# Ordering of the Pool engine's constant fills at the start of the forgetting-attention phase

A Trainium2 kernel in raw Bass, reviewed for correctness before it was run.

## The reference

~~~python
import math
import jax, jax.numpy as jnp
from jax import lax
import numpy as np
D_MODEL = 1024
BATCH = 1
SEQ = 2048
DEPTH = 1
CHUNK = 64
N_META = 16
PREFIX_LEN = 128
HEAD_DIM = 64
A_HEADS = 8
A_KV_HEADS = 2
A_GROUP = A_HEADS // A_KV_HEADS
WINDOW = 128
WINDOW_CHUNKS = WINDOW // CHUNK
B_HEADS = 8
Q_BLOCK = 128
D_MIX = (A_HEADS + B_HEADS) * HEAD_DIM
N_BUCKETS = 32
MAX_DISTANCE = 128
N_GROUPS = 4
EXPERTS_PER_GROUP = 8
N_EXPERTS = N_GROUPS * EXPERTS_PER_GROUP
TOP_K_IN_GROUP = 2
D_EXPERT = 512
MOE_BLOCK = 128
LN_EPS = 1e-5
DN_ALPHA = (2 * DEPTH) ** 0.25
DN_BETA = (8 * DEPTH) ** -0.25
N_IN = 2 * A_HEADS * 0 + A_HEADS * HEAD_DIM + 2 * A_KV_HEADS * HEAD_DIM + 3 * B_HEADS * HEAD_DIM + B_HEADS
kernel_name = "hybrid_swa_sink_fox_hmoe_block"
def layer_norm(x, g, b):
    xf = x.astype(jnp.float32)
    mu = jnp.mean(xf, -1, keepdims=True)
    var = jnp.mean(jnp.square(xf - mu), -1, keepdims=True)
    y = (xf - mu) * lax.rsqrt(var + LN_EPS)
    return (y * g.astype(jnp.float32) + b.astype(jnp.float32)).astype(x.dtype)
def t5_bucket(rel):
    half = N_BUCKETS // 2
    max_exact = half // 2
    n = jnp.abs(rel)
    nf = jnp.maximum(n, 1).astype(jnp.float32)
    large = max_exact + (jnp.log(nf / max_exact) / math.log(MAX_DISTANCE / max_exact)
                         * (half - max_exact)).astype(jnp.int32)
    large = jnp.minimum(large, half - 1)
    return jnp.where(rel > 0, half, 0) + jnp.where(n < max_exact, n, large)
def chunk_band(t):
    lead, ncp = t.shape[0], t.shape[1]
    meta = jnp.broadcast_to(t[:, :1, :N_META], (lead, ncp, N_META) + t.shape[3:])
    segs = [meta]
    for j in range(WINDOW_CHUNKS - 1, 0, -1):
        segs.append(jnp.concatenate([jnp.zeros_like(t[:, :j]), t[:, :-j]], axis=1))
    segs.append(t)
    return jnp.concatenate(segs, axis=2)
def to_padded(t):
    filler = jnp.zeros((t.shape[0], PREFIX_LEN - N_META) + t.shape[2:], t.dtype)
    return jnp.concatenate([t[:, :N_META], filler, t[:, N_META:]], axis=1)
def from_padded(t):
    return jnp.concatenate([t[:, :N_META], t[:, PREFIX_LEN:]], axis=1)
def sliding_sink_attention(q, k, v, sinks, rel_bias, pos, key_real):
    b, lp, _ = q.shape
    ncp = lp // CHUNK
    qc = q.reshape(b, ncp, CHUNK, A_KV_HEADS, A_GROUP, HEAD_DIM)
    kb = chunk_band(k.reshape(b, ncp, CHUNK, A_KV_HEADS, HEAD_DIM))
    vb = chunk_band(v.reshape(b, ncp, CHUNK, A_KV_HEADS, HEAD_DIM))
    kbl = kb.shape[2]
    s = jnp.einsum('bcqhgd,bckhd->bchgqk', qc, kb).astype(jnp.float32) * (HEAD_DIM ** -0.5)
    qpos = pos.reshape(ncp, CHUNK)
    kpos = chunk_band(qpos[None])[0]
    bucket = t5_bucket(kpos[:, None, :] - qpos[:, :, None])
    bias = rel_bias.astype(jnp.float32)[bucket]
    bias = bias.reshape(ncp, CHUNK, kbl, A_KV_HEADS, A_GROUP).transpose(0, 3, 4, 1, 2)
    kmask = chunk_band(key_real.reshape(1, ncp, CHUNK))[0].at[:, :N_META].set(True)
    s = jnp.where(kmask[None, :, None, None, None, :], s + bias[None], -jnp.inf)
    sink = jnp.broadcast_to(sinks.astype(jnp.float32).reshape(1, 1, A_KV_HEADS, A_GROUP, 1, 1),
                            s.shape[:-1] + (1,))
    p = jax.nn.softmax(jnp.concatenate([s, sink], axis=-1), axis=-1)[..., :-1]
    o = jnp.einsum('bchgqk,bckhd->bcqhgd', p.astype(v.dtype), vb)
    return o.reshape(b, lp, A_HEADS * HEAD_DIM)
def forgetting_attention(q, k, v, log_f, key_valid):
    b, lp, _ = q.shape
    q = q.reshape(b, lp, B_HEADS, HEAD_DIM)
    k = k.reshape(b, lp, B_HEADS, HEAD_DIM)
    v = v.reshape(b, lp, B_HEADS, HEAD_DIM)
    cum = jnp.swapaxes(jnp.cumsum(log_f, axis=1), 1, 2)
    idx = jnp.arange(lp)
    outs = []
    for i in range(lp // Q_BLOCK):
        lo, hi = i * Q_BLOCK, (i + 1) * Q_BLOCK
        s = jnp.einsum('bqhd,bkhd->bhqk', q[:, lo:hi], k[:, :hi]).astype(jnp.float32) * (HEAD_DIM ** -0.5)
        s = s + cum[:, :, lo:hi, None] - cum[:, :, None, :hi]
        mask = (idx[None, :hi] <= idx[lo:hi, None]) & key_valid[None, :hi]
        p = jax.nn.softmax(jnp.where(mask, s, -jnp.inf), axis=-1)
        outs.append(jnp.einsum('bhqk,bkhd->bqhd', p.astype(v.dtype), v[:, :hi]))
    return jnp.concatenate(outs, axis=1).reshape(b, lp, B_HEADS * HEAD_DIM)
def hierarchical_moe(h, w_rg, b_rg, w_re, b_re, w_e_gate, w_e_up, w_e_down):
    b, l, d = h.shape
    xt = h.reshape(-1, d)
    m = xt.shape[0]
    xf = xt.astype(jnp.float32)
    g_logits = xf @ w_rg.astype(jnp.float32) + b_rg.astype(jnp.float32)
    g_prob = jax.nn.softmax(g_logits, axis=-1)
    g_idx = jnp.argmax(g_logits, axis=-1)
    g_w = jnp.take_along_axis(g_prob, g_idx[:, None], axis=1)
    e_logits = (xf @ w_re.astype(jnp.float32) + b_re.astype(jnp.float32)).reshape(m, N_GROUPS, EXPERTS_PER_GROUP)
    e_sel = jnp.take_along_axis(e_logits, g_idx[:, None, None], axis=1)[:, 0]
    top_v, top_i = lax.top_k(e_sel, TOP_K_IN_GROUP)
    gate = jax.nn.softmax(top_v, axis=-1) * g_w
    expert = g_idx[:, None].astype(jnp.int32) * EXPERTS_PER_GROUP + top_i.astype(jnp.int32)
    n_assign = m * TOP_K_IN_GROUP
    flat_e = expert.reshape(-1)
    flat_tok = jnp.repeat(jnp.arange(m, dtype=jnp.int32), TOP_K_IN_GROUP)
    flat_g = gate.reshape(-1).astype(h.dtype)
    order = jnp.argsort(flat_e)
    se = flat_e[order]
    counts = jnp.bincount(flat_e, length=N_EXPERTS)
    padded = (counts + MOE_BLOCK - 1) // MOE_BLOCK * MOE_BLOCK
    start = jnp.cumsum(counts) - counts
    pend = jnp.cumsum(padded)
    pstart = pend - padded
    dest = pstart[se] + jnp.arange(n_assign, dtype=jnp.int32) - start[se]
    nb = (n_assign + N_EXPERTS * (MOE_BLOCK - 1) + MOE_BLOCK - 1) // MOE_BLOCK
    prows = nb * MOE_BLOCK
    row_tok = jnp.zeros((prows,), jnp.int32).at[dest].set(flat_tok[order])
    row_g = jnp.zeros((prows,), h.dtype).at[dest].set(flat_g[order])
    blk_e = jnp.minimum(jnp.searchsorted(pend, jnp.arange(nb, dtype=jnp.int32) * MOE_BLOCK, side='right'),
                        N_EXPERTS - 1)
    xs = xt[row_tok].reshape(nb, MOE_BLOCK, d)
    def expert_block(args):
        xb, e = args
        hid = jax.nn.silu(xb @ w_e_gate[e]) * (xb @ w_e_up[e])
        return hid @ w_e_down[e]
    ys = lax.map(expert_block, (xs, blk_e))
    y = jnp.zeros_like(xt).at[row_tok].add(ys.reshape(prows, d) * row_g[:, None])
    return y.reshape(b, l, d)
def setup_inputs(seed: int = 0) -> dict:
    key = jax.random.key(seed)
    ks = jax.random.split(key, 24)
    f32 = jnp.float32
    def nrm(k, shape, scale):
        return jax.random.normal(k, shape, f32) * scale
    return {
        'x': nrm(ks[0], (BATCH, SEQ, D_MODEL), 1.0),
        'meta': nrm(ks[1], (N_META, D_MODEL), 1.0),
        'ln_in_g': 1.0 + nrm(ks[2], (D_MODEL,), 0.02),
        'ln_in_b': nrm(ks[3], (D_MODEL,), 0.02),
        'rel_bias': nrm(ks[4], (N_BUCKETS, A_HEADS), 0.5),
        'w_in': nrm(ks[5], (DEPTH, D_MODEL, N_IN), D_MODEL ** -0.5),
        'b_f': jnp.linspace(1.0, 6.0, B_HEADS, dtype=f32)[None, :] + nrm(ks[6], (DEPTH, B_HEADS), 0.1),
        'sinks': nrm(ks[7], (DEPTH, A_HEADS), 0.5),
        'w_o': nrm(ks[8], (DEPTH, D_MIX, D_MODEL), D_MIX ** -0.5 * DN_BETA),
        'ln1_g': 1.0 + nrm(ks[9], (DEPTH, D_MODEL), 0.02),
        'ln1_b': nrm(ks[10], (DEPTH, D_MODEL), 0.02),
        'w_rg': nrm(ks[11], (DEPTH, D_MODEL, N_GROUPS), D_MODEL ** -0.5),
        'b_rg': nrm(ks[12], (DEPTH, N_GROUPS), 0.01),
        'w_re': nrm(ks[13], (DEPTH, D_MODEL, N_EXPERTS), D_MODEL ** -0.5),
        'b_re': nrm(ks[14], (DEPTH, N_EXPERTS), 0.01),
        'w_e_gate': nrm(ks[15], (DEPTH, N_EXPERTS, D_MODEL, D_EXPERT), D_MODEL ** -0.5),
        'w_e_up': nrm(ks[16], (DEPTH, N_EXPERTS, D_MODEL, D_EXPERT), D_MODEL ** -0.5),
        'w_e_down': nrm(ks[17], (DEPTH, N_EXPERTS, D_EXPERT, D_MODEL), D_EXPERT ** -0.5 * DN_BETA),
        'ln2_g': 1.0 + nrm(ks[18], (DEPTH, D_MODEL), 0.02),
        'ln2_b': nrm(ks[19], (DEPTH, D_MODEL), 0.02),
    }
def reference(x, meta, ln_in_g, ln_in_b, rel_bias, w_in, b_f, sinks, w_o, ln1_g, ln1_b,
              w_rg, b_rg, w_re, b_re, w_e_gate, w_e_up, w_e_down, ln2_g, ln2_b):
    b, s, d = x.shape
    h = jnp.concatenate([jnp.broadcast_to(meta.astype(x.dtype)[None], (b, N_META, d)), x], axis=1)
    h = layer_norm(h, ln_in_g, ln_in_b)
    lp = PREFIX_LEN + s
    idx = jnp.arange(lp, dtype=jnp.int32)
    is_meta = idx < N_META
    is_real = idx >= PREFIX_LEN
    key_valid = is_meta | is_real
    pos = jnp.where(is_real, idx - (PREFIX_LEN - N_META), jnp.where(is_meta, idx, 0))
    sizes = [A_HEADS * HEAD_DIM, A_KV_HEADS * HEAD_DIM, A_KV_HEADS * HEAD_DIM,
             B_HEADS * HEAD_DIM, B_HEADS * HEAD_DIM, B_HEADS * HEAD_DIM, B_HEADS]
    splits = [int(c) for c in np.cumsum(sizes)[:-1]]
    for l in range(DEPTH):
        proj = h @ w_in[l]
        qa, ka, va, qb, kb, vb, fb = jnp.split(proj, splits, axis=-1)
        log_f = jax.nn.log_sigmoid(fb.astype(jnp.float32) + b_f[l].astype(jnp.float32))
        o_a = sliding_sink_attention(to_padded(qa), to_padded(ka), to_padded(va),
                                     sinks[l], rel_bias, pos, is_real)
        o_b = forgetting_attention(to_padded(qb), to_padded(kb), to_padded(vb),
                                   to_padded(log_f), key_valid)
        mix = from_padded(jnp.concatenate([o_a, o_b], axis=-1)) @ w_o[l]
        h = layer_norm(DN_ALPHA * h + mix, ln1_g[l], ln1_b[l])
        ffn = hierarchical_moe(h, w_rg[l], b_rg[l], w_re[l], b_re[l],
                               w_e_gate[l], w_e_up[l], w_e_down[l])
        h = layer_norm(DN_ALPHA * h + ffn, ln2_g[l], ln2_b[l])
    return h[:, N_META:]
_drawn_inputs = setup_inputs
def setup_inputs(seed=0):
    import zlib
    import numpy as np
    out = dict(_drawn_inputs(seed))
    spreads = {}
    factors = {'meta': 8.022,
     'sinks': 64.0,
     'b_rg': 7.108,
     'b_re': 19.711,
     'ln2_g': 8.469,
     'ln2_b': 8.271}
    for name, (base, spread) in spreads.items():
        noise = np.random.default_rng([zlib.crc32(name.encode()), seed]).standard_normal(out[name].shape)
        drawn = base * np.exp(spread * noise) if base else spread * noise
        out[name] = __import__('jax').numpy.asarray(drawn.astype(out[name].dtype))
    for name, factor in factors.items():
        out[name] = (out[name] * factor).astype(out[name].dtype)
    return out
~~~

## The kernel before

This version failed with a data race:

~~~text
RaceCondition: Serialization hazard (Pool instruction with Q7 core 4 writing SBUF partitions 64-79 then Pool instruction with Q7 core 0 writing SBUF partitions 64-79): the earlier instruction is Pool instruction #131 and engine Pool is only synchronized with Pool instructions through #129 when the current instruction issues; two Q7 cores both reading, or both writing, the same 16 SBUF partitions at the same time can corrupt data and hang the Pool engine (seen on trn2 hardware). Make the Pool engine wait for the earlier instruction's completion before it issues the current one.
Earlier instruction:
I-4852 :  PL TensorScalarAffineSelect out=[dt.float32@fox_later_set:[[128, 128], [1, 128]]] in=[R[Pool_val_-243269632_4853], dt.float32@fox_later_set:[[128, 128], [1, 128]]] base=0 pattern=[[1, 128]] channel_multiplier=-1 compare_op=AluOpType.is_ge fill_value=nan  update:S[fox_future_ready]++1
Current instruction:
I-4855 :  PL Memset out=[dt.float32@fox_k_one_set+264192:[[4128, 2], [1, 4128]]] mode=Const constant=1065353216  update:S[fox_ones_ready]++1
~~~

Parts that the change does not touch are left out, as marked.

~~~python
from contextlib import ExitStack
import concourse.bass as bass
from concourse import mybir
ALU = mybir.AluOpType
ACT = mybir.ActivationFunctionType
AX = mybir.AxisListType
F32 = mybir.dt.float32
F32R = mybir.dt.float32r
I32 = mybir.dt.int32
U32 = mybir.dt.uint32
P = 128
D = 1024
KT = D // P
SEQ = 2048
META = 16
TOK = SEQ + META
TILES = SEQ // P
HD = 64
A_HEADS = 8
A_KV = 2
B_HEADS = 8
HEADS = A_HEADS + B_HEADS
CHUNK = 64
N_BUCKETS = 32
MAX_DISTANCE = 128
N_IN = (A_HEADS + 2 * A_KV + 3 * B_HEADS) * HD + B_HEADS
SCALE = HD ** -0.5
EPS = 1e-5
ALPHA = 2 ** 0.25
N_GROUPS = 4
PER_GROUP = 8
N_EXPERTS = N_GROUPS * PER_GROUP
D_EXPERT = 512
NEG = -1e30
SBT = 512
SBS = SEQ // SBT
CHUNKS = (N_IN - B_HEADS) // P
Q_CHUNKS = [0, 1, 2, 3, 6, 7, 8, 9]
K_CHUNKS = [4, 10, 11, 12, 13]
V_CHUNKS = [5, 14, 15, 16, 17]
QK_CHUNKS = sorted(Q_CHUNKS + K_CHUNKS)
GROUP_CHUNKS = 3
GROUPS = CHUNKS // GROUP_CHUNKS
# ... lines 44 to 47 left out
class Space:
# ... lines 49 to 52 left out
    def sb(self, name, shape, dt=F32):
        return self.ctx.enter_context(self.nc.sbuf_tensor(f"{self.phase}_{name}", shape, dt))
    def ps(self, name, shape, dt=F32):
        return self.ctx.enter_context(self.nc.psum_tensor(f"{self.phase}_{name}", shape, dt))
    def sem(self, name):
        self.cleared.append(self.nc.alloc_semaphore(name=f"{self.phase}_{name}"))
# ... lines 59 to 63 left out
    def pool_dma_sem(self, name):
        return self.sems.enter_context(self.nc.semaphore(f"{self.phase}_{name}"))
def row_broadcast(ap, parts):
    return bass.AP(ap.tensor, ap.offset, [[0, parts]] + [list(x) for x in ap.ap])
def phase_project(nc, sems, ident, t, gates):
    with ExitStack() as ctx:
# ... lines 70 to 84 left out
        GW = GROUP_CHUNKS * P
# ... lines 86 to 131 left out
        CPS = CHUNKS + 1
# ... lines 133 to 138 left out
        META_TILE = (0, 0, 0)
# ... lines 140 to 145 left out
        def _(sp):
# ... lines 147 to 152 left out
            def load_w(sb, g):
                G = GROUPS * sb + g
# ... lines 155 to 227 left out
        def _(act):
            def weights_high(sb, g):
                G = GROUPS * sb + g
# ... lines 231 to 303 left out
        def _(dve):
            def weights_low(sb, g):
                G = GROUPS * sb + g
# ... lines 307 to 447 left out
def phase_window(nc, sems, ident, t, gates):
    with ExitStack() as ctx:
        m = Space(nc, ctx, "win", sems)
        PREV = META + CHUNK
        SPAN = PREV + P
        R0 = SPAN - META + CHUNK - 65
        TAB = 320
        assert R0 == 191
        PAD = CHUNK - META
# ... lines 457 to 745 left out
                pe.wait_ge(q_split, n + 1)
                for h in range(A_HEADS):
                    kv = h // (A_HEADS // A_KV)
                    if h % 2 == 0:
                        wait(pe, biased, A_HEADS * (n - 1) + h + 2)
                    out = ps_s[h // 2][:, h % 2, 0:SPAN]
                    nc.tensor.matmul(out, q_two[:, slot, h], window_of(k_hi, kv, n), start=True, stop=False)
                    done = nc.tensor.matmul(out, q_two[:, slot, h], window_of(k_lo, kv, n), start=False, stop=True)
                    if h % 2:
                        done.then_inc(s_done, 1)
            def turn(n, slot, use, i):
                heads = range(4 * (i // 2), 4 * (i // 2) + 4)
                if i % 2 == 0:
                    pe.wait_ge(probs, A_HEADS * n + 2 * i + 4)
                wait(pe, pT_act if i % 2 else pT_dve, 2 * n + i // 2)
                for j, h in enumerate(heads):
                    out = ps_pT[:, i % 2, j * P:(j + 1) * P]
                    if i % 2 == 0:
                        done = nc.tensor.transpose(out[0:PREV], s[:, slot, h, 0:PREV], ident[:])
                    else:
                        done = nc.tensor.transpose(out, s[:, slot, h, PREV:SPAN], ident[:])
                done.then_inc(p_turned, 1)
            def values(n, slot, use, kv):
                if kv == 0:
                    pe.wait_ge(v_in[slot], 48 * (use + 1))
                wait(pe, o_ready, 2 * n - 1 + kv)
                pe.wait_ge(pT_dve, 2 * n + kv + 1)
                pe.wait_ge(pT_act, 2 * n + kv + 1)
                cols = slice(kv * HD, (kv + 1) * HD)
                nc.tensor.matmul(ps_o[kv][0:HD], v_prev[0:PREV, slot, cols], pT[0:PREV, 2 * kv], start=True, stop=False)
                nc.tensor.matmul(ps_o[kv][0:HD], v_cur[:, slot, cols], pT[:, 2 * kv + 1], start=False, stop=True
                                 ).then_inc(pv_used, 1)
            def turn_back(n, slot, use):
                for kv in range(A_KV):
                    pe.wait_ge(oT_out, 2 * n + kv + 1)
                    for j in range(4):
                        done = nc.tensor.transpose(ps_o[kv][:, j * P:(j + 1) * P], oT[:, kv, j * P:(j + 1) * P], ident[:])
                    done.then_inc(o_turned, 1)
            def attend(n, slot, use):
                turn(n, slot, use, 0)
                turn(n, slot, use, 1)
                turn(n, slot, use, 2)
                values(n, slot, use, 0)
                turn(n, slot, use, 3)
                values(n, slot, use, 1)
            def body(n, slot, use):
                scores(n, slot, use)
                if not is_tile(n, 0):
                    if not is_tile(n, 1):
                        turn_back(*before(*before(n, slot, use)))
                    attend(*before(n, slot, use))
                if is_tile(n, TILES - 1):
                    turn_back(*before(n, slot, use))
                    attend(n, slot, use)
                    turn_back(n, slot, use)
            tiles(pe, body)
def row_chunks(i):
    keys = P * (i + 1) + META
    widths = [512] * (keys // 512) + [keys % 512]
    if keys % 512 == META and keys > 512:
        widths[-2:] = [512 - P, P + META]
    return [(sum(widths[:c]), width) for c, width in enumerate(widths)]
def key_blocks(g):
    first = 4 * g
    blocks = []
    for b in range(first + 5):
        skip = max(0, P * b - META - SBT * g)
        keys = META if b == first + 4 else P
        masked = 0 if b < first else min(P, SBT - skip) - (META if b == first else 0)
        blocks.append((b, keys, skip, SBT - skip, masked))
    return blocks
def phase_forget(nc, sems, ident, t):
    with ExitStack() as ctx:
        m = Space(nc, ctx, "fox", sems)
        GROUPS4 = TILES // 4
        UNITS = B_HEADS * GROUPS4
        BLOCKS = TILES + 1
        DIAG = P + META
        AUG = HD + 2
        MASK = -2.0 ** 100
        R_BANKS, T_BANKS = 2, 3
        P_SLOTS = 4
        LAG = 3
        units = [(h, g) for h in range(B_HEADS) for g in range(GROUPS4)]
        rows, blocks, rows_before, blocks_before = [], [], [0], [0]
        for n, (h, g) in enumerate(units):
            rows += [(n, j, c, key, width) for j in range(4)
                     for c, (key, width) in enumerate(row_chunks(4 * g + j))]
            blocks += [(n, *block) for block in key_blocks(g)]
            rows_before.append(len(rows))
            blocks_before.append(len(blocks))
        k_raw = m.sb("k_raw", [P, TOK])
        q_raw = m.sb("q_raw", [P, SEQ])
        v_raw = m.sb("v_raw", [P, BLOCKS, HD])
        k_two = m.sb("k_two", [P, 2, TOK], F32R)
        k_one = m.sb("k_one", [AUG, 2, TOK], F32R)
        q_two = m.sb("q_two", [P, 2, SEQ], F32R)
        q_low = m.sb("q_low", [P, 2, SEQ], F32R)
        v_hi = m.sb("v_hi", [P, 2, BLOCKS, P], F32R)
        v_lo = m.sb("v_lo", [P, 2, BLOCKS, HD], F32R)
        ncum = m.sb("ncum", [P, 2, TOK])
        cum_rows = m.sb("cum_rows", [B_HEADS, TOK])
        ncumT = m.sb("ncumT", [P, BLOCKS, B_HEADS])
        future = m.sb("future", [P, DIAG])
        future_r = m.sb("future_r", [P, DIAG], F32R)
        later = m.sb("later", [P, P])
        later_r = m.sb("later_r", [P, P], F32R)
        ident_r = m.sb("ident_r", [P, P], F32R)
        mx = [m.sb(f"mx{g}", [P, 4, g + 2]) for g in range(GROUPS4)]
        ntop = m.sb("ntop", [P, 2, 4])
        top_two = m.sb("top_two", [P, 2, 4, 2], F32R)
        p = m.sb("p", [P, P_SLOTS, SBT])
        p_hi = m.sb("p_hi", [P, P_SLOTS, SBT], F32R)
        p_lo = m.sb("p_lo", [P, P_SLOTS, SBT], F32R)
        inv = m.sb("inv", [HD, 2, SBT])
        o = m.sb("o", [HD, 2, SBT])
        ps_r = [m.ps(f"ps_r{i}", [P, 512]) for i in range(R_BANKS)]
        ps_t = [m.ps(f"ps_t{i}", [P, 512]) for i in range(T_BANKS)]
        ps_o = [m.ps(f"ps_o{i}", [P, 512]) for i in range(2)]
        ps_top = m.ps("ps_top", [P, 512])
        ones_ready = m.sem("ones_ready")
        future_ready = m.sem("future_ready")
        masks_ready = m.sem("masks_ready")
        lowest = m.sem("lowest")
        cum_rows_in = m.sem("cum_rows_in")
        cum_turned = m.sem("cum_turned")
        ncumT_ready = m.sem("ncumT_ready")
        cum_in = [m.sem(f"cum_in{i}") for i in range(2)]
        k_in = m.sem("k_in")
        q_in = m.sem("q_in")
        v_in = m.sem("v_in")
        k_high = m.sem("k_high")
        q_high = m.sem("q_high")
        v_high = m.sem("v_high")
        k_split = m.sem("k_split")
        q_split = m.sem("q_split")
        v_split = m.sem("v_split")
        rows_done = m.sem("rows_done")
        biased = m.sem("biased")
        maxed = m.sem("maxed")
        top_high = m.sem("top_high")
        top_split = m.sem("top_split")
        top_turned = m.sem("top_turned")
        top_ready = m.sem("top_ready")
        s_done = m.sem("s_done")
        probs = m.sem("probs")
        p_split = m.sem("p_split")
        pv_done = m.sem("pv_done")
        inverse = m.sem("inverse")
        o_ready = m.sem("o_ready")
        o_stored = [m.pool_dma_sem(f"o_stored{i}") for i in range(2)]
        block = ctx.enter_context(nc.Block())
        HALVES = [(0, TOK // 2), (TOK // 2, TOK)]
        def steps(turn_at):
            for n in range(-1, UNITS):
                events = []
                if n + 1 < UNITS:
                    ahead = range(rows_before[n + 1], rows_before[n + 2])
                    events += [(0.72 * (i + 0.5) / len(ahead), "scores", r) for i, r in enumerate(ahead)]
                    events.append((turn_at, "tops", n + 1))
                if n >= 0:
                    now = range(blocks_before[n], blocks_before[n + 1])
                    events += [((i + 0.5) / len(now), "block", k) for i, k in enumerate(now)]
                    head, g = units[n]
                    if g in (1, 2) and head + 1 < B_HEADS:
                        events += [((part + 0.5) / 4, "split", (head + 1, 4 * (g - 1) + part)) for part in range(4)]
                for _, what, which in sorted(events, key=lambda event: event[0]):
                    yield what, which
        @block.sync
        def _(sp):
            sp.dma_start(cum_rows[:], t["ncum"]).then_inc(cum_rows_in, 16)
            for h in range(B_HEADS):
                row = h * HD
                cols = slice(A_KV * HD + row, A_KV * HD + row + HD)
                wait(sp, k_split, 2 * h)
                for half in range(2):
                    sp.dma_start(k_raw[half * HD:half * HD + HD],
                                 t["kT"][A_KV * HD + row:A_KV * HD + row + HD, :]).then_inc(k_in, 16)
                wait(sp, q_split, 2 * h)
                for half in range(2):
                    sp.dma_start(q_raw[half * HD:half * HD + HD],
                                 t["qT"][A_HEADS * HD + row:A_HEADS * HD + row + HD, :]).then_inc(q_in, 16)
                if h >= 2:
                    sp.wait_ge(biased, rows_before[GROUPS4 * (h - 1)])
                sp.dma_start(ncum[:, h % 2], row_broadcast(t["ncum"][h], P)).then_inc(cum_in[h % 2], 16)
                if h == 0:
                    sp.wait_ge(ones_ready, 3)
                wait(sp, v_split, h)
                sp.dma_start(v_raw[:, 0:TILES], t["v"][0:SEQ, cols].rearrange("(b p) d -> p b d", p=P)
                             ).then_inc(v_in, 16)
                sp.dma_start(v_raw[0:META, TILES], t["v"][SEQ:TOK, cols]).then_inc(v_in, 16)
        @block.gpsimd
        def _(pool):
            nc.gpsimd.memset(future[:], 0.0).then_inc(future_ready, 1)
            nc.gpsimd.memset(later[:], 0.0).then_inc(future_ready, 1)
            pool.wait_ge(future_ready, 2)
            nc.gpsimd.affine_select(out=future[:], in_=future[:], compare_op=ALU.is_ge, fill=MASK, base=META,
                                    pattern=[[-1, DIAG]], channel_multiplier=1).then_inc(future_ready, 1)
            nc.gpsimd.affine_select(out=later[:], in_=later[:], compare_op=ALU.is_ge, fill=MASK, base=0,
                                    pattern=[[1, P]], channel_multiplier=-1).then_inc(future_ready, 1)
            nc.gpsimd.memset(k_one[HD:AUG].bitcast(F32), 1.0).then_inc(ones_ready, 1)
            nc.gpsimd.memset(v_raw[:, TILES], 0.0).then_inc(ones_ready, 1)
            nc.gpsimd.memset(v_hi[:, :, :, HD:P].bitcast(F32), 1.0).then_inc(ones_ready, 1)
            for n, (h, g) in enumerate(units):
                pool.wait_ge(o_ready, n + 1)
                pool.dma_start(t["oT"][h * HD:(h + 1) * HD, g * SBT:(g + 1) * SBT], o[:, n % 2]
                               ).then_inc(o_stored[n % 2], 16)
            for i in range(2):
                pool.wait_ge(o_stored[i], 16 * UNITS // 2)
        @block.scalar
        def _(act):
            def split_high(h, part):
                u = h % 2
                a, b = HALVES[part % 2]
                if part < 2:
                    act.wait_ge(k_in, 32 * (h + 1))
                    if h >= 2:
                        act.wait_ge(s_done, blocks_before[GROUPS4 * (h - 1)])
                    nc.scalar.activation(k_two[:, u, a:b], k_raw[:, a:b], ACT.Copy).then_inc(k_high, 1)
                elif part < 4:
                    nc.scalar.activation(k_one[0:HD, u, a:b], k_raw[0:HD, a:b], ACT.Copy).then_inc(k_high, 1)
                elif part < 6:
                    act.wait_ge(q_in, 32 * (h + 1))
                    a, b = (SEQ // 2 * (part % 2), SEQ // 2 * (part % 2 + 1))
                    nc.scalar.activation(q_two[:, u, a:b], q_raw[:, a:b], ACT.Copy).then_inc(q_high, 1)
                elif part == 6:
                    act.wait_ge(v_in, 32 * (h + 1))
                    if h >= 2:
                        act.wait_ge(pv_done, blocks_before[GROUPS4 * (h - 1)])
                    nc.scalar.activation(v_hi[:, u, :, 0:HD], v_raw[:], ACT.Copy).then_inc(v_high, 1)
            def copy_tops(n):
                h, g = units[n]
                act.wait_ge(top_turned, n + 1)
                nc.scalar.activation(q_low[HD:AUG, h % 2, g * SBT:(g + 1) * SBT], ps_top[0:2], ACT.Copy
                                     ).then_inc(top_ready, 1)
            def exponentials(k):
                n, b, keys, skip, width, masked = blocks[k]
                bank, slot, bias = ps_t[k % T_BANKS], k % P_SLOTS, ncumT[0:keys, b, units[n][0]:units[n][0] + 1]
                act.wait_ge(s_done, k + 1)
                wait(act, pv_done, k + 1 - P_SLOTS)
                nc.scalar.activation(p[0:keys, slot, 0:width], bank[0:keys, 0:width], ACT.Exp, bias=bias)
                nc.scalar.activation(p_hi[0:keys, slot, 0:width], bank[0:keys, 0:width], ACT.Exp, bias=bias
                                     ).then_inc(probs, 1)
            act.wait_ge(future_ready, 4)
            nc.scalar.activation(future_r[:], future[:], ACT.Copy).then_inc(masks_ready, 1)
            nc.scalar.activation(later_r[:], later[:], ACT.Copy).then_inc(masks_ready, 1)
            nc.scalar.activation(ident_r[:], ident[:], ACT.Copy).then_inc(masks_ready, 1)
            for part in range(7):
                split_high(0, part)
            act.wait_ge(cum_turned, 1)
            nc.scalar.activation(ncumT[:].rearrange("p b h -> p (b h)"), ps_top[:, 0:BLOCKS * B_HEADS], ACT.Copy
                                 ).then_inc(ncumT_ready, 1)
            act.wait_ge(ncumT_ready, 1)
            for what, which in steps(0.87):
                if what == "block":
                    exponentials(which)
                elif what == "tops":
                    copy_tops(which)
                elif what == "split":
                    split_high(*which)
        @block.vector
        def _(dve):
            def split_low(h, part):
                u = h % 2
                a, b = HALVES[part % 2]
                if part in (2, 3):
                    dve.wait_ge(k_high, 4 * h + part - 1)
                    nc.vector.tensor_tensor(k_two[HD:P, u, a:b], k_raw[HD:P, a:b], k_two[HD:P, u, a:b].bitcast(F32),
                                            ALU.subtract).then_inc(k_split, 1)
                elif part in (5, 6):
                    dve.wait_ge(q_high, 2 * h + part - 4)
                    a, b = (SEQ // 2 * (part - 5), SEQ // 2 * (part - 4))
                    nc.vector.tensor_tensor(q_low[0:HD, u, a:b], q_raw[0:HD, a:b], q_two[0:HD, u, a:b].bitcast(F32),
                                            ALU.subtract).then_inc(q_split, 1)
                elif part == 7:
                    dve.wait_ge(v_high, h + 1)
                    nc.vector.tensor_tensor(v_lo[:, u], v_raw[:], v_hi[:, u, :, 0:HD].bitcast(F32),
                                            ALU.subtract).then_inc(v_split, 1)
            def maxima(r):
                n, j, c, key, width = rows[r]
                h, g = units[n]
                if g == 0 and j == 0 and c == 0:
                    dve.wait_ge(cum_in[h % 2], 16 * (h // 2 + 1))
                dve.wait_ge(rows_done, r + 1)
                bank = ps_r[r % R_BANKS][:, 0:width]
                nc.vector.tensor_tensor_reduce(out=bank, in0=bank, in1=ncum[:, h % 2, key:key + width],
                                               scale=1.0, scalar=10 * MASK, op0=ALU.add, op1=ALU.max,
                                               accum_out=mx[g][:, j, c:c + 1]).then_inc(biased, 1)
            def tops(n):
                h, g = units[n]
                slot = n % 2
                dve.wait_ge(biased, rows_before[n + 1])
                nc.vector.tensor_reduce(ntop[:, slot], mx[g][:], AX.X, ALU.max, negate=True).then_inc(maxed, 1)
                dve.wait_ge(maxed, n + 1)
                wait(dve, top_turned, n - 1)
                nc.vector.tensor_copy(top_two[:, slot, :, 0], ntop[:, slot]).then_inc(top_high, 1)
                dve.wait_ge(top_high, n + 1)
                nc.vector.tensor_tensor(top_two[:, slot, :, 1], ntop[:, slot], top_two[:, slot, :, 0].bitcast(F32),
                                        ALU.subtract).then_inc(top_split, 1)
            def probabilities_low(k):
                n, b, keys, skip, width, masked = blocks[k]
                slot = k % P_SLOTS
                dve.wait_ge(probs, k + 1)
                nc.vector.tensor_tensor(p_lo[0:keys, slot, 0:width], p[0:keys, slot, 0:width],
                                        p_hi[0:keys, slot, 0:width].bitcast(F32), ALU.subtract).then_inc(p_split, 1)
            def divide(n):
                dve.wait_ge(pv_done, blocks_before[n + 1])
                wait(dve, o_ready, n - 1)
                nc.vector.reciprocal(inv[:, n % 2], ps_o[n % 2][HD:P]).then_inc(inverse, 1)
                dve.wait_ge(inverse, n + 1)
                wait(dve, o_stored[n % 2], 16 * (n // 2))
                nc.vector.tensor_tensor(o[:, n % 2], ps_o[n % 2][0:HD], inv[:, n % 2], ALU.mult).then_inc(o_ready, 1)
            for g in range(GROUPS4):
                nc.vector.memset(mx[g][:], 10 * MASK).then_inc(lowest, 1)
            for part in range(8):
                split_low(0, part)
            dve.wait_ge(lowest, GROUPS4)
            for what, which in steps(0.74):
                if what == "block":
                    n = blocks[which][0]
                    probabilities_low(which)
                    if n > 0 and which == blocks_before[n] + LAG:
                        divide(n - 1)
                elif what == "scores":
                    maxima(which)
                elif what == "tops":
                    tops(which)
                elif what == "split":
                    split_low(*which)
            divide(UNITS - 1)
        @block.tensor
        def _(pe):
            def scores(r):
                n, j, c, key, width = rows[r]
                h, g = units[n]
                i, u = 4 * g + j, h % 2
                if g == 0 and j == 0 and c == 0:
                    pe.wait_ge(k_split, 2 * (h + 1))
                    pe.wait_ge(k_high, 4 * (h + 1))
                    pe.wait_ge(q_split, 2 * (h + 1))
                wait(pe, biased, r + 1 - R_BANKS)
                out, queries, keys = ps_r[r % R_BANKS], slice(i * P, (i + 1) * P), slice(key, key + width)
                last = key + width == P * (i + 1) + META
                nc.tensor.matmul(out[:, 0:width], q_two[:, u, queries], k_two[:, u, keys], start=True, stop=False)
                done = nc.tensor.matmul(out[:, 0:width], q_low[0:HD, u, queries], k_one[0:HD, u, keys],
                                        start=False, stop=not last)
                if last:
                    done = nc.tensor.matmul(out[:, width - P:width], ident_r[:], future_r[:, META:DIAG],
                                            start=False, stop=True)
                done.then_inc(rows_done, 1)
            def turn_tops(n):
                pe.wait_ge(top_split, n + 1)
                wait(pe, top_ready, n)
                for j in range(4):
                    done = nc.tensor.transpose(ps_top[0:2, j * P:(j + 1) * P], top_two[:, n % 2, j].bitcast(F32), ident[:])
                done.then_inc(top_turned, 1)
            def block_scores(k):
                n, b, keys, skip, width, masked = blocks[k]
                h, g = units[n]
                u = h % 2
                wait(pe, probs, k + 1 - T_BANKS)
                out, key, queries = ps_t[k % T_BANKS], slice(b * P, b * P + keys), slice(g * SBT + skip, (g + 1) * SBT)
                nc.tensor.matmul(out[0:keys, 0:width], k_two[:, u, key], q_two[:, u, queries], start=True, stop=False)
                if b == 0:
                    pe.wait_ge(top_ready, n + 1)
                done = nc.tensor.matmul(out[0:keys, 0:width], k_one[:, u, key], q_low[0:AUG, u, queries],
                                        start=False, stop=not masked)
                if masked:
                    first = META if b == 4 * g else 0
                    done = nc.tensor.matmul(out[0:keys, 0:masked], ident_r[0:keys, 0:keys],
                                            later_r[0:keys, first:first + masked], start=False, stop=True)
                done.then_inc(s_done, 1)
            def values(k):
                n, b, keys, skip, width, masked = blocks[k]
                h, g = units[n]
                u, slot, out, last = h % 2, k % P_SLOTS, ps_o[n % 2], b == 4 * g + 4
                if b == 0:
                    pe.wait_ge(v_split, h + 1)
                    wait(pe, o_ready, n - 1)
                pe.wait_ge(p_split, k + 1)
                high, low = p_hi[0:keys, slot, 0:width], p_lo[0:keys, slot, 0:width]
                nc.tensor.matmul(out[:, skip:SBT], v_hi[0:keys, u, b], high, start=b == 0, stop=False)
                nc.tensor.matmul(out[:, skip:SBT], v_hi[0:keys, u, b], low, start=False, stop=last)
                nc.tensor.matmul(out[0:HD, skip:SBT], v_lo[0:keys, u, b], high, start=False, stop=last
                                 ).then_inc(pv_done, 1)
            pe.wait_ge(cum_rows_in, 16)
            for b in range(BLOCKS):
                keys = META if b == TILES else P
                done = nc.tensor.transpose(ps_top[0:keys, b * B_HEADS:(b + 1) * B_HEADS],
                                           cum_rows[:, b * P:b * P + keys], ident[0:B_HEADS, 0:B_HEADS])
            done.then_inc(cum_turned, 1)
            pe.wait_ge(ncumT_ready, 1)
            pe.wait_ge(masks_ready, 3)
            pe.wait_ge(ones_ready, 3)
            for what, which in steps(0.81):
                if what == "block":
                    block_scores(which)
                    if which >= LAG:
                        values(which - LAG)
                elif what == "scores":
                    scores(which)
                elif what == "tops":
# ... lines 1148 to 1150 left out
def phase_mix(nc, sems, ident, t, logits):
    with ExitStack() as ctx:
        m = Space(nc, ctx, "mix", sems)
        NR = N_GROUPS + N_EXPERTS
# ... lines 1155 to 1162 left out
        WK = A_HEADS * HD // P
# ... lines 1164 to 1370 left out
ROWS = 64
NOBODY = 4 * SEQ
LEAST_PAIRS = 2 * SEQ // P // 2
def phase_route(nc, sems, ident, t, logits, route):
    with ExitStack() as ctx:
        m = Space(nc, ctx, "route", sems)
        T, G, E, X = TILES, N_GROUPS, PER_GROUP, N_EXPERTS
# ... lines 1378 to 1560 left out
def phase_experts(nc, sems, ident, t, route):
    with ExitStack() as ctx:
        m = Space(nc, ctx, "moe", sems)
        DT = D_EXPERT // P
        RING = 4
# ... lines 1566 to 1613 left out
        GU_POOL = [2, 5]
        DN_POOL = [1]
        GU_DVE = [k for k in range(KT) if k not in GU_POOL]
        DN_DVE = [k for k in range(DT) if k not in DN_POOL]
        GU_STEP = len(GU_DVE) // len(GU_POOL)
        DN_STEP = len(DN_DVE) // len(DN_POOL)
# ... lines 1620 to 1984 left out
def hybrid_block_kernel(nc, t):
    with ExitStack() as ctx:
        for name, shape in (("h", (SEQ, D)), ("qT", (HEADS * HD, SEQ)), ("kT", ((A_KV + B_HEADS) * HD, TOK)),
# ... lines 1988 to 1990 left out
            t[name] = nc.dram_tensor(name, shape, F32, kind="Internal").ap()
        ident = ctx.enter_context(nc.sbuf_tensor("ident", [P, P], F32))
# ... lines 1993 to 2012 left out
_INS = ['x', 'meta', 'ln_in_g', 'ln_in_b', 'rel_bias', 'w_in', 'b_f', 'sinks', 'w_o', 'ln1_g', 'ln1_b',
        'w_rg', 'b_rg', 'w_re', 'b_re', 'w_e_gate', 'w_e_up', 'w_e_down', 'ln2_g', 'ln2_b']
def kernel(**inputs):
# ... lines 2016 to 2021 left out
    for name in _INS:
        a = _np.ascontiguousarray(inputs[name])
        arrays[f"in_{name}_dram"] = a
        t[name] = nc.dram_tensor(f"in_{name}_dram", a.shape, _mybir.dt.from_np(a.dtype), kind="ExternalInput").ap()
    t["out"] = nc.dram_tensor("out_0_dram", (1, SEQ, D), F32, kind="ExternalOutput").ap()
# ... lines 2027 to 2030 left out
~~~

## The change

The change orders the set-up work that the Pool engine does for the forgetting-attention phase. The two-row fill of ones in `k_one` starts at partition 64, so its Q7 core mapping differs from that of the 128-partition fills around it. Pool now waits for both `affine_select` masks before that fill, and for that fill before it goes on to `v_raw` and `v_hi`. The rest of the phase should run as it was written.

~~~diff
--- before.py
+++ after.py
@@ -942,9 +942,11 @@
             nc.gpsimd.affine_select(out=future[:], in_=future[:], compare_op=ALU.is_ge, fill=MASK, base=META,
                                     pattern=[[-1, DIAG]], channel_multiplier=1).then_inc(future_ready, 1)
             nc.gpsimd.affine_select(out=later[:], in_=later[:], compare_op=ALU.is_ge, fill=MASK, base=0,
                                     pattern=[[1, P]], channel_multiplier=-1).then_inc(future_ready, 1)
+            pool.wait_ge(future_ready, 4)
             nc.gpsimd.memset(k_one[HD:AUG].bitcast(F32), 1.0).then_inc(ones_ready, 1)
+            pool.wait_ge(ones_ready, 1)
             nc.gpsimd.memset(v_raw[:, TILES], 0.0).then_inc(ones_ready, 1)
             nc.gpsimd.memset(v_hi[:, :, :, HD:P].bitcast(F32), 1.0).then_inc(ones_ready, 1)
             for n, (h, g) in enumerate(units):
                 pool.wait_ge(o_ready, n + 1)
~~~

## The check

The check is the build for the chip, then a run in the instruction-level simulator with its race detector on. The run must end, and the outputs must be finite and agree with the reference within bounds. The ways it can end:

A. it passes
B. a data race: two accesses to the same memory (SBUF, PSUM or DRAM) that nothing orders, a PSUM bank conflict among them
C. a semaphore race: a wait that different increments can meet, or an increment or clear that is not ordered with a wait and can change what the wait sees
D. deadlock or hang: instructions wait on each other for ever, whether the build finds the cycle, the simulator stops, or the run times out
E. NaN or inf turns up in an output or on the way
F. wrong values: finite, but they differ from the reference by more than the check allows
G. a read of memory that was never written or still holds another tile's data, or an access out of bounds
H. the build refuses the kernel: no space, an operand or instruction that the hardware rules do not allow, or a check of the builder such as low-precision accumulation
I. the chip stops the program with an error

## The review, before the run

**The reported hazard.** `k_one[HD:AUG]` covers partitions 64-65 and is served by Q7 core 0. The neighbouring 128-partition instructions serve those partitions with core 4.
- `future_ready` gets two memset increments and two `affine_select` increments. `pool.wait_ge(future_ready, 4)` therefore needs all four.
- `pool.wait_ge(ones_ready, 1)` can only be met by the `k_one` memset, because the other two increments are issued after the wait.
- The `v_raw` and `v_hi` memsets both span 128 partitions, so each core keeps its own partitions.
- SP and PE wait for `ones_ready` 3, which is still the total. Neither new wait blocks on work that follows it.

The hazard is closed. The old run stopped at the start of this phase, so everything after that point is unproven.

**`k_raw`, the place that deserves the least trust.** Each head's `k_raw` has these readers:
- ACT parts 0 and 1 copy it to `k_two`, bringing `k_high` to 4h+1 and 4h+2.
- ACT parts 2 and 3 run `nc.scalar.activation(k_one[0:HD, u, a:b], k_raw[0:HD, a:b], ACT.Copy)`, bringing `k_high` to 4h+3 and 4h+4.
- DVE parts 2 and 3 subtract, after `dve.wait_ge(k_high, 4 * h + part - 1)`, which is 4h+1 and 4h+2. They raise `k_split`.

SP reloads the single-buffered `k_raw` behind `wait(sp, k_split, 2 * h)` alone. At h=1 that is `k_split` 2. It proves that both DVE subtractions of head 0 are done and, through them, `k_high` 2. It says nothing about `k_high` 3 and 4, the two `k_one` copies that read `k_raw[0:64]`.

SP's only other wait so far is `ones_ready`, which comes from Pool. The waits on `q_split` and `v_split` come after the `k_raw` loads in the iteration. The DMA that writes `k_raw[0:HD]` for head 1 is thus unordered with ACT's reads for head 0.

Later heads leave a gap too. DVE learns of part 2 through the `probs` waits between the split steps, but both engines place part 3 at 0.875 of the same unit. The second half's `k_one` copy stays uncovered. PE does wait for `k_high` 4(h+1), but SP has no matching wait. A detector that tracks how far each engine is synchronised, as the earlier message shows, should report this at the first reload.

**Checked and found safe**
- `q_raw`: `q_split` follows both ACT copies, since DVE waits for 2h+1 and 2h+2.
- `v_raw`: `v_split` follows `v_high`. The zero fill of block 16 precedes its DMA through `ones_ready` 3.
- `k_two`, `k_one`, `q_two`: for h>=2, ACT waits `s_done` through head h-2 before overwriting.
- `ncum`: the reload waits `biased` through head h-2.
- `p`, `p_hi`, `p_lo`: four slots, with ACT waiting `pv_done` k-3.
- PSUM: `ps_r` takes 2 banks, `ps_t` 3, `ps_o` 2 and `ps_top` 1, eight in all. Reuse is guarded by `biased`, `probs`, `o_ready` and `top_ready`.
- `mx`: `row_chunks` gives at most g+2 chunks, and unused entries hold 10*MASK.
- Masks: the `future_r` columns from META give q >= c. `later_r` with `first` = META handles the shifted first block.
- SBUF: about 174 KB per partition for this phase's tensors, which fits.

**Smaller doubts.** The `ncumT` copy reads `ps_top[:, 0:136]`, but block 16's transpose writes only partitions 0-15 of the last eight columns. The remaining values are never used as a bias, and earlier phases have probably written that bank. This copy also comes after ACT part 6, later than the `k_raw` reload is likely to be. The fp32 fills through `bitcast` write 1.0, which is exact.

Chances: A 7%, B 84%, C 1%, D 1%, E 2%, F 2%, G 1%, H 2%, I 0%.

Forecast: B

## The result

The version failed with a data race.

~~~text
RaceCondition: Single-core race (core 0)
WRITE(fox_k_raw) without proper synchronization with prior op READ(fox_k_raw) which is Activation instruction #408, but this WRITE is only synchronized with Activation instructions through #407. The current op is SDMA packets on HWDGE queue of SP (qSPDynamicHW) engines 0,1,2,3,4,5,6,7,8,9,10,11,12,13,14,15 (#143 on engine 0).
Prior Instruction I-4936 : ACT Activation out=[dt.float32r@fox_k_one_set:[[4128, 64], [1, 1032]]] in=[dt.float32@fox_k_raw_set:[[2064, 64], [1, 1032]], 0, 1, 0] func=ActivationFunctionType.Copy  update:S[fox_k_high]++1
Current Instruction I-4769 :  SP DMACopy wait:S[fox_k_split]>=2 out=[dt.float32@fox_k_raw_set:[[2064, 64], [1, 2064]]] in=[dt.float32@kT_set+396288:[[2064, 64], [1, 2064]]] queue=qSPDynamicHW mode=Copy oob_is_err=True cce_op=AluOpType.bypass single_packet=False ant_dge_precooked=False  update:S[fox_k_in]+=16
~~~

## The repair

A later version passed the same check. Against the failing version:

~~~diff
--- before.py
+++ after.py
@@ -911,18 +911,19 @@
                         events += [((part + 0.5) / 4, "split", (head + 1, 4 * (g - 1) + part)) for part in range(4)]
                 for _, what, which in sorted(events, key=lambda event: event[0]):
                     yield what, which
         @block.sync
         def _(sp):
             sp.dma_start(cum_rows[:], t["ncum"]).then_inc(cum_rows_in, 16)
             for h in range(B_HEADS):
                 row = h * HD
                 cols = slice(A_KV * HD + row, A_KV * HD + row + HD)
+                wait(sp, k_high, 4 * h)
                 wait(sp, k_split, 2 * h)
                 for half in range(2):
                     sp.dma_start(k_raw[half * HD:half * HD + HD],
                                  t["kT"][A_KV * HD + row:A_KV * HD + row + HD, :]).then_inc(k_in, 16)
                 wait(sp, q_split, 2 * h)
                 for half in range(2):
                     sp.dma_start(q_raw[half * HD:half * HD + HD],
                                  t["qT"][A_HEADS * HD + row:A_HEADS * HD + row + HD, :]).then_inc(q_in, 16)
                 if h >= 2:
@@ -989,21 +990,22 @@
                 nc.scalar.activation(p_hi[0:keys, slot, 0:width], bank[0:keys, 0:width], ACT.Exp, bias=bias
                                      ).then_inc(probs, 1)
             act.wait_ge(future_ready, 4)
             nc.scalar.activation(future_r[:], future[:], ACT.Copy).then_inc(masks_ready, 1)
             nc.scalar.activation(later_r[:], later[:], ACT.Copy).then_inc(masks_ready, 1)
             nc.scalar.activation(ident_r[:], ident[:], ACT.Copy).then_inc(masks_ready, 1)
             for part in range(7):
                 split_high(0, part)
             act.wait_ge(cum_turned, 1)
-            nc.scalar.activation(ncumT[:].rearrange("p b h -> p (b h)"), ps_top[:, 0:BLOCKS * B_HEADS], ACT.Copy
-                                 ).then_inc(ncumT_ready, 1)
-            act.wait_ge(ncumT_ready, 1)
+            for keys, bs in ((P, slice(0, TILES)), (META, slice(TILES, BLOCKS))):
+                nc.scalar.activation(ncumT[0:keys, bs].rearrange("p b h -> p (b h)"),
+                                     ps_top[0:keys, bs.start * B_HEADS:bs.stop * B_HEADS], ACT.Copy).then_inc(ncumT_ready, 1)
+            act.wait_ge(ncumT_ready, 2)
             for what, which in steps(0.87):
                 if what == "block":
                     exponentials(which)
                 elif what == "tops":
                     copy_tops(which)
                 elif what == "split":
                     split_high(*which)
         @block.vector
         def _(dve):
@@ -1121,28 +1123,28 @@
                 n, b, keys, skip, width, masked = blocks[k]
                 h, g = units[n]
                 u, slot, out, last = h % 2, k % P_SLOTS, ps_o[n % 2], b == 4 * g + 4
                 if b == 0:
                     pe.wait_ge(v_split, h + 1)
                     wait(pe, o_ready, n - 1)
                 pe.wait_ge(p_split, k + 1)
                 high, low = p_hi[0:keys, slot, 0:width], p_lo[0:keys, slot, 0:width]
                 nc.tensor.matmul(out[:, skip:SBT], v_hi[0:keys, u, b], high, start=b == 0, stop=False)
-                nc.tensor.matmul(out[:, skip:SBT], v_hi[0:keys, u, b], low, start=False, stop=last)
-                nc.tensor.matmul(out[0:HD, skip:SBT], v_lo[0:keys, u, b], high, start=False, stop=last
+                nc.tensor.matmul(out[0:HD, skip:SBT], v_lo[0:keys, u, b], high, start=False, stop=False)
+                nc.tensor.matmul(out[:, skip:SBT], v_hi[0:keys, u, b], low, start=False, stop=last
                                  ).then_inc(pv_done, 1)
             pe.wait_ge(cum_rows_in, 16)
             for b in range(BLOCKS):
                 keys = META if b == TILES else P
                 done = nc.tensor.transpose(ps_top[0:keys, b * B_HEADS:(b + 1) * B_HEADS],
                                            cum_rows[:, b * P:b * P + keys], ident[0:B_HEADS, 0:B_HEADS])
             done.then_inc(cum_turned, 1)
-            pe.wait_ge(ncumT_ready, 1)
+            pe.wait_ge(ncumT_ready, 2)
             pe.wait_ge(masks_ready, 3)
             pe.wait_ge(ones_ready, 3)
             for what, which in steps(0.81):
                 if what == "block":
                     block_scores(which)
                     if which >= LAG:
                         values(which - LAG)
                 elif what == "scores":
                     scores(which)
~~~

## Which parts matter

Each of these was run through the same check:

- only the part of the repair at lines 920 to 920 (from `wait(sp, k_split, 2 * h)`) of the failing version: read memory that it had not written, or went out of bounds ("RuntimeError: Attempt to read data for psum tensor fox_ps_top (id: 19) accessed memory that's potentially conflicting with /   - win_ps_o1 (line 56, ")
- the repair without its part at lines 998 to 1000 (from `nc.scalar.activation(ncumT[:].rearrange("p b h -> p (b h)"), ps_top[:,`) of the failing version: read memory that it had not written, or went out of bounds ("RuntimeError: Attempt to read data for psum tensor fox_ps_top (id: 19) accessed memory that's potentially conflicting with /   - win_ps_o1 (line 56, ")
- the repair without its part at lines 1139 to 1139 (from `pe.wait_ge(ncumT_ready, 1)`) of the failing version: failed with a data race ("PsumBankConflict: PSUM bank conflict (core 0): PE WRITE(fox_ps_top) and the earlier Activation READ(fox_ps_top) both use PSUM bank 7, partitions 0-31, and nothing orders them: the earlier instruction is Activation instruction #414 and engine PE is only synchronized with Activation instructions through #413. Two engines may not access one 2048-byte PSUM bank within the same 32-partition quadrant at the same time, reads included and whether or not their bytes overlap (here partitions 0-15 on Activation and 0-1 on PE): the bank is one single-ported RAM per ")
- only the part of the repair at lines 998 to 1000 (from `nc.scalar.activation(ncumT[:].rearrange("p b h -> p (b h)"), ps_top[:,`) of the failing version: failed with a data race, as before
- only the part of the repair at lines 1130 to 1131 (from `nc.tensor.matmul(out[:, skip:SBT], v_hi[0:keys, u, b], low, start=Fals`) of the failing version: failed with a data race, as before
- only the part of the repair at lines 1139 to 1139 (from `pe.wait_ge(ncumT_ready, 1)`) of the failing version: failed with a data race, as before

## Why

**The fault.** `k_raw` has a single buffer. Its reload for the next head is guarded by one of its two readers only. In `@block.sync`, the loads of `k_raw` stand behind `wait(sp, k_split, 2 * h)`.

DVE raises `k_split` in parts 2 and 3 of `split_low`, after `dve.wait_ge(k_high, 4 * h + part - 1)`. ACT raises `k_high` four times per head:
- parts 0 and 1 copy `k_raw` to `k_two`;
- parts 2 and 3 copy `k_raw[0:HD, a:b]` to `k_one[0:HD, u, a:b]`.

For head 0, DVE waits for `k_high` 1 and then 2. A `k_split` of 2 therefore proves the two `k_two` copies and both subtractions. It proves nothing about the `k_one` copies, which bring `k_high` to 3 and 4.

**The message.** The blocked write is `SP DMACopy wait:S[fox_k_split]>=2` from `kT_set+396288`. That offset is 192 × 2064, and 192 is `A_KV*HD + row` with row 64, so this is the h=1 load. Its destination has 64 partitions and no offset, so it is half 0.

The unordered read goes to `fox_k_one_set` with 1032 columns and no offset, so it is part 2 of head 0, Activation instruction #408. SP is ordered through #407, which is part 1 with `k_high` 2. This is the `k_high` value that `k_split` 2 carries to SP.

**Relation to the change.** The `k_raw` code is the same before and after it. The two Pool waits removed the earlier stop at `k_one[HD:AUG]`, and the run then reached this older fault. No run takes one of the two waits away, so whether both are needed is not settled.

**The repair.** `wait(sp, k_high, 4 * h)` makes SP wait for all four copies of the previous head. Head h cannot supply those increments early: its part 0 waits for `k_in` at 32(h+1), which needs this very load. The line orders the write after the reads, so it is a cure. With it alone, the run no longer reported this race and stopped at `fox_ps_top`. None of the other parts alone changed the first failure.

**Second fault, hidden behind the first.** The copy to `ncumT` reads `ps_top[:, 0:BLOCKS * B_HEADS]`, which is 136 columns on 128 partitions. Block 16 is transposed into `ps_top[0:keys, ...]` with `keys = META`. Columns 128-135 of partitions 16-127 are therefore never written in this phase, and the tool names `win_ps_o1` as the conflicting tensor.

Splitting the copy by `(P, slice(0, TILES))` and `(META, slice(TILES, BLOCKS))` reads only written bytes. It removes the read itself. The repair without that part fails at `fox_ps_top`.

`pe.wait_ge(ncumT_ready, 2)` goes with the split. There are now two copies, and PE must see both before it writes `ps_top` again. Without it, PE is ordered only through #413, nothing orders #414's read of bank 7 before PE's write, and the run ends in a `PsumBankConflict`.

**Not settled.** The exchange of the last two matmuls in `values` leaves the race as it was when applied alone. The repair without it was not run, so whether it is needed is unknown. The same gap for later heads follows from the code, but the tool stopped at head 1.

## On a chip

Yes, it can do harm: if the reload lands before ACT has read its input, part of `k_one` for head 0 would hold head 1's keys, and the `q_low` score term would be wrong, with nothing in the printed code to notice it. On the chip only timing keeps the two apart. This rests on the code and on the Trainium skill, "Trainium Architecture — The Big Picture", which says that engines run independently and that unsynchronised access to the same memory is a real hazard.

## The review in hindsight

The review named the cause and chose the right letter. The deciding step was to list every reader of `k_raw` and then ask what `k_split` 2 carries with it: "It says nothing about `k_high` 3 and 4, the two `k_one` copies that read `k_raw[0:64]`." It also predicted the first reload as the place of the report.

Its real flaw is in the smaller doubts. It saw that block 16's transpose fills only partitions 0-15 and closed the matter with "The remaining values are never used as a bias, and earlier phases have probably written that bank." That an earlier phase wrote the bank was taken as reassurance. The runs show it is the fault itself: the tool refuses the read as potentially conflicting with `win_ps_o1`, although the values are never used as a bias. The review had already compared the destination `ps_top[0:keys, ...]`, with `keys = META` for the last block, with the full-height read; what it missed is that this read, of bytes that still hold another tile's data, is itself refused. The review was right that this copy comes later than the race.

## What to carry to other kernels

When a single buffer is reloaded, list every instruction that reads it on every engine, and check that the reload's waits cover each of them. A semaphore from one reader proves that reader's own work up to the increment and what it had waited for; it does not prove another engine's later reads. When one copy is split into two that both raise its semaphore, check every wait on that semaphore against the new count. A copy out of PSUM should read only the partitions and columns written in its own phase, even where the extra values are never used.
